# A change to a kernel

A Trainium2 kernel in Tile for eight cores. Each change is traced through the code before it is run; then its result is given, and at the end why.

## The inputs

From the reference program:

~~~python
D_MODEL = 1024
BATCH = 1
SEQ = 512
DEPTH = 2
GRID_W = 64
CTX_LEN = 256
EPS = 1e-6
N_Q_HEADS = 8
N_KV_HEADS = 2
HEAD_DIM = 64
Q_PER_KV = N_Q_HEADS // N_KV_HEADS
ATTN_WIDTH = N_Q_HEADS * HEAD_DIM
KV_WIDTH = N_KV_HEADS * HEAD_DIM
Q_BLOCK = 128
ROPE_THETA = 10000.0
POOL_WINDOWS = (2, 4, 8, 16)
POOL_GROUP = 128
POOL_WIDTH = POOL_GROUP * len(POOL_WINDOWS)
SG_GROUPS = 4
SG_GROUP_WIDTH = 128
SG_CHUNK = 128
SG_WIDTH = SG_GROUPS * SG_GROUP_WIDTH
CONV_WIDTH = 512
CONV_K = 3
EVEN_IN = ATTN_WIDTH + 2 * KV_WIDTH + POOL_WIDTH
ODD_IN = 2 * SG_WIDTH + 3 * CONV_WIDTH
MIX_WIDTH = ATTN_WIDTH + POOL_WIDTH
N_GROUPS = 4
EXPERTS_PER_GROUP = 4
N_EXPERTS = N_GROUPS * EXPERTS_PER_GROUP
TOP_K = 2
D_EXPERT = 256
kernel_name = 'hybrid_diffusion_attn_pool_sgmlp_conv_hmoe'
~~~

The reference program's inputs, by name, type and shape, before any split over the cores:

~~~text
x: bfloat16 [1, 512, 1024]
c: bfloat16 [1, 1024]
ctx: bfloat16 [1, 256, 1024]
c_ctx: bfloat16 [1024]
mod_w: bfloat16 [2, 1024, 6144]
mod_b: bfloat16 [2, 6144]
norm1_g: bfloat16 [2, 1024]
norm2_g: bfloat16 [2, 1024]
even_w_in: bfloat16 [1, 1024, 1280]
q_gain: bfloat16 [1, 64]
k_gain: bfloat16 [1, 64]
pool_w: bfloat16 [1, 4, 128, 128]
pool_scale: bfloat16 [1, 512]
even_w_out: bfloat16 [1, 1024, 1024]
odd_w_in: bfloat16 [1, 1024, 2560]
sg_gain: bfloat16 [1, 4, 128]
sg_w: bfloat16 [1, 4, 128, 128]
sg_b: bfloat16 [1, 4, 128]
conv_w: bfloat16 [1, 3, 1, 512]
odd_w_out: bfloat16 [1, 1024, 1024]
router_g_w: bfloat16 [2, 1024, 4]
router_g_b: bfloat16 [2, 4]
router_e_w: bfloat16 [2, 1024, 16]
router_e_b: bfloat16 [2, 16]
w_gate: bfloat16 [2, 16, 1024, 256]
w_up: bfloat16 [2, 16, 1024, 256]
w_down: bfloat16 [2, 16, 256, 1024]
~~~

## The kernel

This version passes the check below. Parts that the changes do not touch are left out, as marked.

~~~python
import numpy as np
import ml_dtypes
import concourse.bass as bass
from concourse import mybir
from concourse.kernels.custom_comms import mesh
AF = mybir.ActivationFunctionType
ALU = mybir.AluOpType
AX = mybir.AxisListType
BF = mybir.dt.bfloat16
F32 = mybir.dt.float32
G = [list(range(8))]
EPS = 1e-6
LNEXP = "natural_log_exp_and_others"
# ... lines 14 to 22 left out
def _consts():
    ident = np.eye(128)
    bd = np.kron(np.eye(2), np.full((64, 64), 1.0 / 64))
# ... lines 26 to 35 left out
    ones = np.ones((128, 128))
    cb = np.concatenate([ident, bd, rot, ones_d, e, ones], axis=1).astype(ml_dtypes.bfloat16)
# ... lines 38 to 47 left out
    for r in range(8):
        tok = 64 * r - 8 + np.arange(80)
        pool[r, :80] = (tok >= 0) & (tok < 512)
        for g, w in enumerate((2, 4, 8, 16)):
            t = 64 * r + np.arange(64)
            lo = np.clip(t - w // 2, 0, 512)
            hi = np.clip(t + w - w // 2, 0, 512)
# ... lines 55 to 60 left out
def kernel(tc, ins, outs):
    nc = tc.nc
    V, S, P, T, SY = nc.vector, nc.scalar, nc.gpsimd, nc.tensor, nc.sync
# ... lines 64 to 70 left out
    def sb(name, bufs=1):
        cm = tc.sbuf_pool(name=name, bufs=bufs)
        return cm
    with sb("main") as mp, nc.allow_low_precision("bf16 intermediates"), nc.allow_non_contiguous_dma("small tables"):
        S.preload_act_table_set(LNEXP)
        pid = SY.partition_id()
        pidA = S.partition_id()
        pidP = P.partition_id()
        pidV = V.partition_id()
        def tile(shape, dt, name, bufs=None):
            if name[:2] in ("e0", "e1"):
                name = "e" + name[2:]
            return mp.tile(shape, dt, name=name, tag=name, **({} if bufs is None else {"bufs": bufs}))
# ... lines 84 to 88 left out
        RING = 13
        gates = {}
        pending_gate = []
        def gate(name):
            pending_gate.append(name)
        def open_gate(name, inst):
            for i in gates.get(name, ()):
                tc.add_manual_dep(i, inst.ins.name, mybir.DependencyInfo(mybir.DependencyClass.Sync, mybir.DependencyReason.DATA), reason="weights behind an exchange")
        def wload(out_ap, in_ap):
            i = SY.dma_start(out=out_ap, in_=in_ap).ins
            if len(chain) >= DEPTH:
                tc.add_manual_dep(i, chain[-DEPTH].name, mybir.DependencyInfo(mybir.DependencyClass.Sync, mybir.DependencyReason.DATA), reason="bounded DMA queue")
            chain.append(i)
            while pending_gate:
                gates.setdefault(pending_gate.pop(), []).append(i)
        def wload_k(out_t, in_ap, n=2):
            src = in_ap.rearrange("(k p) n -> p k n", p=128)
            for k in range(0, 8, n):
                wload(out_t[:, k : k + n, :], src[:, k : k + n, :])
        def wslot(name, k=8):
            return mp.tile([128, k, 4096 // k], BF, name=name, tag="wring", bufs=RING)
# ... lines 110 to 117 stand in the diff
        cb = tile([128, 768], BF, "cb")
        SY.dma_start(out=cb[:], in_=cb_d[:, :])
        ident, bd, rotm, ones_d, emat, ones = (cb[:, 128 * i : 128 * (i + 1)] for i in range(6))
        mwA = mp.tile([128, 8, 256], BF, name="mwA", tag="e_hT")
        wload_k(mwA, ins["mod_w"][0, :, bass.ds(pid * 256, 256)], 4)
        vt2 = tile([96, 128], BF, "vt2")
        SY.dma_start(out=vt2[:], in_=ins["mod_b"].rearrange("l (k p) -> (l k) p", p=128))
        vt3 = tile([54, 128], BF, "vt3")
        SY.dma_start(out=vt3[0:16, :], in_=ins["norm1_g"].rearrange("l (k p) -> (l k) p", p=128))
        SY.dma_start(out=vt3[16:32, :], in_=ins["norm2_g"].rearrange("l (k p) -> (l k) p", p=128))
        for i, nm in ((0, "q_gain"), (1, "k_gain")):
            SY.dma_start(out=vt3[32 + i : 33 + i, :].rearrange("a (h d) -> a h d", h=2), in_=ins[nm][0:1, :].unsqueeze(1).to_broadcast([1, 2, 64]))
        SY.dma_start(out=vt3[34:38, :], in_=ins["pool_scale"].rearrange("l (k p) -> (l k) p", p=128))
        SY.dma_start(out=vt3[38:50, :], in_=ins["conv_w"][0, :, 0, :].rearrange("w (k p) -> (w k) p", p=128))
        wi = ins["even_w_in"][0]
# ... lines 133 to 135 left out
        SY.dma_start(out=rope[:], in_=rope_d[bass.ds(pid, 1), :, :].rearrange("a p n -> (a p) n"))
        wq = wslot("wq")
        wload_k(wq, wi[:, 0:512])
# ... lines 139 to 141 left out
        SY.dma_start(out=ptab[:], in_=pool_d[bass.ds(pid, 1), :].to_broadcast([128, 336]))
        poolw = tile([128, 4, 128], BF, "poolw")
        SY.dma_start(out=poolw[:], in_=ins["pool_w"][0].rearrange("g c d -> c g d"))
        gate("kv")
        mwB = wslot("mwB")
        wload_k(mwB, ins["mod_w"][0, :, bass.ds(pid * 512 + 2048, 512)])
        wo0p, wo0a = wslot("wo0p", 4), wslot("wo0a", 4)
        wo = ins["even_w_out"][0]
        for j in range(4):
            wload(wo0p[:, j, :], wo[512 + 128 * j : 640 + 128 * j, :])
        for hf in range(2):
            wload(wo0a[64 * hf : 64 * hf + 64, :, :], wo[256 * hf : 256 * hf + 256, :].rearrange("(k p) n -> p k n", p=64))
        wo0 = [wo0a[:, i, :] for i in range(4)] + [wo0p[:, i, :] for i in range(4)]
# ... lines 155 to 165 left out
        def load_moe(l):
# ... lines 167 to 173 left out
            for e in range(2):
                for m in range(2):
                    wload(d[:, 2 * e + m, :], ins["w_down"][l, e, 128 * m : 128 * m + 128, :])
            wg.append(g[:].rearrange("p (e k) n -> p e k n", e=2))
            wu.append(u[:].rearrange("p (e k) n -> p e k n", e=2))
            wd.append(d[:].rearrange("p (e m) n -> p e m n", e=2))
        load_moe(0)
        mwL = []
        for hf in range(2):
            t_ = mp.tile([128, 8, 384], BF, name=f"mwL{hf}", tag="wring", bufs=RING)
            wload_k(t_, ins["mod_w"][1, :, bass.ds(pid * 768 + 384 * hf, 384)], 4)
            mwL.append(t_)
        sgw = tile([64, 4, 128], BF, "sgw")
        SY.dma_start(out=sgw[:], in_=ins["sg_w"][0, :, bass.ds((pid % 2) * 64, 64), :].rearrange("g p q -> p g q"))
        sgb = tile([1, 4, 64], BF, "sgb")
        SY.dma_start(out=sgb[:], in_=ins["sg_b"][0:1, :, bass.ds((pid % 2) * 64, 64)])
        sgg = tile([64, 512], BF, "sgg")
        SY.dma_start(out=sgg[:], in_=ins["sg_gain"][0:1].rearrange("a g c -> a (g c)").to_broadcast([64, 512]))
        w1 = ins["odd_w_in"][0]
        wi1 = {}
        for lo in (512, 1024, 2048, 0, 1536):
            wi1[lo] = wslot(f"wi1_{lo}")
            if lo == 0:
                for q in range(4):
                    gate(f"a2a0{q}")
                    wload(wi1[lo][:, 2 * q : 2 * q + 2, :], w1[256 * q : 256 * q + 256, lo : lo + 512].rearrange("(k p) n -> p k n", p=128))
            else:
                wload_k(wi1[lo], w1[:, lo : lo + 512])
        wo1 = []
        for hf in range(2):
            t_ = wslot(f"wo1_{hf}", 4)
# ... lines 205 to 210 stand in the diff
        V.memset(epst[:], EPS)
        mxz = tile([128, 4, 64], BF, "mxz")
        P.memset(mxz[:], 0.0)
        zr = tile([128, 10, 4, 2], F32, "zr")
        P.memset(zr[:], 0.0)
        z = tile([128, 4, 66], F32, "z")
        P.memset(z[:], 0.0)
        vs = tile([128, 6, 2, 65], BF, "vs")
        P.memset(vs[:], 1.0)
        kvall = tile([128, 2, 8, 96], BF, "kvall")
        mAr = tile([128, 8, 4], F32, "mAr")
        rcv = {"B": tile([128, 8, 4], F32, "rcvB"), "L": tile([128, 8, 6], F32, "rcvL")}
        cc_open = []
        def cc_begin(outs_, n):
            if cc_open:
                cc_open.pop().__exit__(None, None, None)
            cm = tc.collective(replica_groups=G, shared_outs=outs_, sems=n)
            cc = cm.__enter__()
            cc_open.append(cm)
            return cc, list(cc.sems)
        def xch(ccs, out_ap, in_ap, pattern="R P f -> S P R f", a2a=False):
            cc, free = ccs
            sem = free.pop(0)
            kw = {"rearrange" if a2a else "repeat": pattern}
            inc = cc.remote_dma_broadcast_einops(out_ap, in_ap, remote_sem=sem, **kw)
            cc.wait_inc(sem, inc, acquire=[out_ap])
        ccA = cc_begin([mAr[:], kvall[:], rcv["B"][:]], 3)
        pp = tc.psum_pool(name="ps", bufs=1)
        pspool = pp.__enter__()
        def bank(tag, shape, dt, name):
# ... lines 241 to 246 stand in the diff
        def bt(ap, n=8):
            return ap.unsqueeze(2).to_broadcast([128, n, 64])
        xT = tile([128, 8, 64], F32, "xT")
        mix0 = tile([128, 8, 64], BF, "mix0")
        mod1 = tile([128, 2, 16], F32, "mod1")
        mB = tile([128, 32], F32, "mB")
# ... lines 253 to 259 stand in the diff
        ce = tile([128, 16], F32, "ce")
        S.activation(out=ce[:], in_=ct[:], func=AF.Exp, scale=-1.0)
        V.tensor_scalar_add(out=ce[:], in0=ce[:], scalar1=1.0)
        V.reciprocal(out=ce[:], in_=ce[:])
        sc = tile([128, 16], BF, "sc")
        V.tensor_mul(out=sc[:], in0=ct[:], in1=ce[:])
        scv = sc[:].rearrange("p (v k) -> p k v", v=2)
        xn = mp.tile([112, 1024], BF, name="xn", tag="e_yr1")
        ss = tile([112, 1], F32, "ss")
        S.activation(out=xn[:], in_=xr[:], func=AF.Square, scale=1.0 / 32.0, accum_out=ss[:])
# ... lines 270 to 311 stand in the diff
            for k in range(8):
                T.matmul(ps[:, 0:32], lhsT=wkv[:, k, c0 : c0 + 128], rhs=aC[:, k, :], start=False, stop=k == 7, skip_group_check=True)
        kg, qg = vc[:, 33:34], vc[:, 32:33]
        k_sq = tile([128, 96], BF, "k_sq")
# ... lines 316 to 322 stand in the diff
        k_l1 = tile([128, 96], F32, "k_l1")
        rsqrt(k_l1[:], prk[:, 0, 0:96], k_l0[:])
        t1 = tile([128, 64], F32, "k_t1")
        t2 = tile([128, 64], F32, "k_t2")
        V.scalar_tensor_tensor(out=t1[:], in0=psk[:, 32:96], scalar=kg, in1=cos, op0=ALU.mult, op1=ALU.mult)
        V.tensor_mul(out=t2[:], in0=prk[:, 1, 0:64], in1=sin)
        V.tensor_add(out=t1[:], in0=t1[:], in1=t2[:])
        S.copy(out=kvT[:, 1, :], in_=psvv[:])
# ... lines 331 to 361 stand in the diff
                T.matmul(psp[:, g, 64:80], lhsT=wp[:, k, 128 * g : 128 * g + 128], rhs=aH[:, k, :], start=False, stop=k == 7, skip_group_check=True)
# ... lines 363 to 369 stand in the diff
        s2 = tile([128, 4, 80], F32, "s2")
        s4 = tile([128, 3, 80], F32, "s4")
        s8 = tile([128, 2, 80], F32, "s8")
        s16 = tile([128, 1, 80], F32, "s16")
        P.tensor_add(out=s2[:, :, 1:79], in0=pm[:, :, 0:78], in1=pm[:, :, 1:79])
        P.tensor_add(out=s4[:, :, 2:78], in0=s2[:, 1:4, 1:77], in1=s2[:, 1:4, 3:79])
        P.tensor_add(out=s8[:, :, 4:76], in0=s4[:, 1:3, 2:74], in1=s4[:, 1:3, 6:78])
        P.tensor_add(out=s16[:, :, 8:72], in0=s8[:, 1:2, 4:68], in1=s8[:, 1:2, 12:76])
        dd = tile([128, 4, 64], F32, "dd")
        db = tile([128, 4, 64], BF, "db")
# ... lines 380 to 443 stand in the diff
            for j, (t_, c0_) in enumerate(w):
                for k in range(8):
                    T.matmul(ps[:, j : j + 1], lhsT=t_[:, k, c0_ : c0_ + 128], rhs=sc[:, k : k + 1], start=k == 0, stop=k == 7)
            snd = tile([128, n], F32, "snd" + key)
            V.tensor_copy(out=snd[:], in_=ps[:])
# ... lines 449 to 461 stand in the diff
                for i, m in enumerate(ms):
                    T.matmul(ps[:, k, :], lhsT=w[m][:, 128 * k : 128 * k + 128], rhs=mix[:, m, :], start=k + i == 0, stop=False, skip_group_check=True)
            return ps
        def proj_rest(ps, w, mix, ms, h, g, name):
            tmp = tile([128, 8, 64], F32, "o_tmp")
            hn = tile([128, 8, 64], F32, name)
            for hf in range(2):
                c = slice(4 * hf, 4 * hf + 4)
                for k in range(4 * hf, 4 * hf + 4):
                    for i, m in enumerate(ms):
                        T.matmul(ps[:, k, :], lhsT=w[m][:, 128 * k : 128 * k + 128], rhs=mix[:, m, :], start=False, stop=i == len(ms) - 1, skip_group_check=True)
            for hf in range(2):
                c = slice(4 * hf, 4 * hf + 4)
                V.tensor_mul(out=tmp[:, c], in0=ps[:, c], in1=bt(g[:, c], 4))
                V.tensor_add(out=hn[:, c], in0=tmp[:, c], in1=h[:, c])
            return hn
        class Norm:
            def __init__(self, A, B, tag):
                self.A, self.B = A, B
                self.sq = tile([128, 8, 64], BF, "n_sq")
                self.hA = tile([128, 8, 64], F32, "n_hA")
                self.ps = bank(tag, [128, 64], F32, "n_ps")
            def stats(self, h, lo, hi):
                S.activation(out=self.sq[:, lo:hi], in_=h[:, lo:hi], func=AF.Square)
                for k in range(lo, hi):
                    T.matmul(self.ps[:], lhsT=ones_d, rhs=self.sq[:, k, :], start=k == 0, stop=k == 7)
            def scale(self, h, lo, hi):
                V.tensor_mul(out=self.hA[:, lo:hi], in0=h[:, lo:hi], in1=bt(self.A[:, lo:hi], hi - lo))
            def finish(self, sent=None):
                l0 = tile([128, 64], F32, "n_l0")
                l1 = tile([128, 64], F32, "n_l1")
                rsqrt(l1[:], self.ps[:], l0[:])
                t = tile([128, 8, 64], BF, "n_t")
                for hf in range(2):
                    c = slice(4 * hf, 4 * hf + 4)
                    V.tensor_mul(out=self.hA[:, c], in0=self.hA[:, c], in1=l1[:].unsqueeze(1).to_broadcast([128, 4, 64]))
                    self.last = V.tensor_add(out=t[:, c], in0=self.hA[:, c], in1=bt(self.B[:, c], 4))
                    if sent is not None:
                        sent(hf, t)
                return t
        def moe_buffers(l):
# ... lines 503 to 529 stand in the diff
            V.memset(ep[:], -1e30)
            V.tensor_copy(out=gp[:, 0:4], in_=pl[:, 0:4])
            g8 = tile([64, 8], F32, "e_g8")
# ... lines 533 to 537 left out
            S.activation(out=ge[:], in_=gp[:, 0:4], func=AF.Exp, bias=gm[:], accum_out=gs[:])
# ... lines 539 to 541 left out
            V.tensor_mul(out=em[:], in0=pl[:, 4:20].rearrange("p (g e) -> p g e", g=4), in1=goh[:].unsqueeze(2).to_broadcast([64, 4, 4]))
            V.tensor_reduce(out=ep[:, 0:4], in_=em[:].rearrange("p g e -> p e g"), axis=AX.X, op=ALU.add)
# ... lines 544 to 548 left out
            S.activation(out=ee[:], in_=ep[:, 0:4], func=AF.Exp, bias=nme[:])
            S.preload_act_table_set(SILU)
            we = tile([64, 4], F32, "e_we")
            ws = tile([64, 1], F32, "e_ws")
            V.scalar_tensor_tensor(out=we[:], in0=ep[:, 0:4], scalar=e8[:, 1:2], in1=ee[:], op0=ALU.is_ge, op1=ALU.mult, accum_out=ws[:])
            V.tensor_mul(out=ws[:], in0=ws[:], in1=gs[:])
            V.reciprocal(out=ws[:], in_=ws[:])
# ... lines 556 to 568 stand in the diff
                sg = tile([128, 512], BF, "e_sg", bufs=2)
# ... lines 570 to 575 stand in the diff
            gu(0, 1, 1)
            act(0, 1)
            gu(1, 0, 0)
            gu(1, 0, 1)
            bcast(1)
            act(1, 0)
# ... lines 582 to 606 stand in the diff
            down(0, (0, 1, 2))
            down(0, (3,))
            send(0)
            down(1, (0, 1, 2, 3))
            send(1)
            down(2, (0, 1, 2, 3))
            send(2)
# ... lines 614 to 628 stand in the diff
        h2 = tile([128, 8, 64], F32, "h2")
        nrm2 = []
        def piece0(q, pq):
            if q == 0:
                mod_add(mL, 48, "L")
                for c0, v0 in ((8, 8), (32, 24)):
                    V.scalar_tensor_tensor(out=mL[:, c0 : c0 + 8], in0=mL[:, c0 : c0 + 8], scalar=1.0, in1=vc[:, v0 : v0 + 8], op0=ALU.add, op1=ALU.mult)
                nrm2.append(Norm(mL[:, 8:16], mL[:, 0:8], "W"))
            for i in range(2):
# ... lines 638 to 656 stand in the diff
            for j in range(4):
# ... lines 658 to 668 stand in the diff
            c = slice(128 * g, 128 * g + 128)
            S.activation(out=vsq[:, c], in_=pv[:, c], func=AF.Square, scale=128.0 ** -0.5, accum_out=vms[:, g : g + 1])
        pvg = tile([64, 512], F32, "pvg")
        V.tensor_mul(out=pvg[:], in0=pv[:], in1=sgg[:])
        vl0 = tile([64, 4], F32, "vl0")
        vl1 = tile([64, 4], F32, "vl1")
        rsqrt(vl1[:], vms[:], vl0[:])
        hx = tile([128, 4, 64], F32, "hx")
        S.copy(out=hx[:], in_=phx)
# ... lines 678 to 684 stand in the diff
        V.tensor_copy(out=ze[:, :, 0:1], in_=z[:, :, 1:2])
        V.tensor_copy(out=ze[:, :, 1:2], in_=z[:, :, 64:65])
        xch(c2, zr[:, 1:9].rearrange("p r a b -> p r (a b)"), ze[:].rearrange("p a b -> p (a b)"))
# ... lines 688 to 743 stand in the diff
~~~

## The check

Each version is built for the chip and then run in the instruction-level simulator with its race detector on. The run must end, and the outputs must be finite and agree with the reference within bounds. A version can fail by a data race, a semaphore race, a deadlock, NaN or inf, wrong values, a read of memory that it has not written, or a refusal by the build. The simulator fills memory that was never written with NaN and refuses most reads of bytes that still belong to an earlier tile. Tile gives a tile its slot at its first write; tiles of one tag take their slots in the order in which the code first writes them, while other ready work may be reordered; a deadlock over slots is found when the kernel is built.

## Change 1, to the kernel above

~~~diff
--- before.py
+++ after.py
@@ -110,8 +110,8 @@
         xr = mp.tile([112, 1024], BF, name="xr", tag="e_yr0")
         S.dma_start(out=xr[0:64, :], in_=ins["x"][0, bass.ds(pidA * 64, 64), :])
         S.dma_start(out=xr[64:96, :], in_=ins["ctx"][0])
-        S.dma_start(out=xr[96:104, :], in_=ins["x"][0, bass.ds(((pidA + 1) % 8) * 64, 8), :])
-        S.dma_start(out=xr[104:112, :], in_=ins["x"][0, bass.ds(((pidA + 7) % 8) * 64 + 56, 8), :])
+        P.dma_start(out=xr[96:104, :], in_=ins["x"][0, bass.ds(((pidP + 1) % 8) * 64, 8), :])
+        P.dma_start(out=xr[104:112, :], in_=ins["x"][0, bass.ds(((pidP + 7) % 8) * 64 + 56, 8), :])
         vt1 = tile([16, 128], BF, "vt1")
         SY.dma_start(out=vt1[0:8, :], in_=ins["c"][0].rearrange("(k p) -> k p", p=128))
         SY.dma_start(out=vt1[8:16, :], in_=ins["c_ctx"][:].rearrange("(k p) -> k p", p=128))
@@ -205,6 +205,7 @@
             for j in range(4):
                 wload(t_[:, j, :], ins["odd_w_out"][0, 512 * hf + 128 * j : 512 * hf + 128 * j + 128, :])
                 wo1.append(t_[:, j, :])
+        gate("vn")
         load_router(1)
         load_moe(1)
         epst = tile([128, 1], F32, "epst")
@@ -241,6 +242,10 @@
             return pspool.tile(shape, dt, name=name, tag=tag)
         def pair(tag, name):
             return pspool.tile([128, 2, 512], F32, name=name, tag=tag)
+        def warm(n):
+            wt = bank("W", [128, 512], F32, "warm")
+            for _ in range(n):
+                T.matmul(wt[:], lhsT=ident, rhs=cb[:, 0:512], start=True, stop=True)
         def rsqrt(out_ap, in_ap, tmp_ap):
             S.activation(out=tmp_ap, in_=in_ap, func=AF.Ln, bias=epst[0 : in_ap.shape[0], :])
             S.activation(out=out_ap, in_=tmp_ap, func=AF.Exp, scale=-0.5)
@@ -253,7 +258,7 @@
         mL = tile([128, 48], F32, "mL")
         vb = tile([128, 96], F32, "vb")
         vc = tile([128, 50], F32, "vc")
-        pst = bank("s0", [128, 16], BF, "pst")
+        pst = bank("s2", [128, 16], BF, "pst")
         T.transpose(pst[:], vt1[:], ident[0:16, 0:16])
         ct = tile([128, 16], F32, "ct")
         V.tensor_copy(out=ct[:], in_=pst[:])
@@ -270,42 +275,46 @@
         rs0 = tile([112, 1], F32, "rs0")
         rs = tile([112, 1], F32, "rs")
         rsqrt(rs[:], ss[:], rs0[:])
-        V.tensor_scalar_mul(out=xn[:], in0=xr[:], scalar1=rs[:])
-        psm = bank("s1", [128, 2, 2], F32, "psm")
+        psv2 = bank("d0", [128, 96], BF, "psv2")
+        psv3 = bank("d1", [128, 50], BF, "psv3")
+        psm = bank("s2", [128, 2, 2], F32, "psm")
         for j in range(2):
             for k in range(8):
                 T.matmul(psm[:, j, :], lhsT=mwA[:, k, 128 * j : 128 * j + 128], rhs=scv[:, k, :], start=k == 0, stop=k == 7)
         mAs = tile([128, 4], F32, "mAs")
         V.tensor_copy(out=mAs[:], in_=psm[:].rearrange("p a b -> p (a b)"))
         xch(ccA, mAr[:], mAs[:])
-        pxn = bank("s2", [128, 8, 112], BF, "pxn")
-        for k in range(8):
-            T.transpose(pxn[:, k, :], xn[:, 128 * k : 128 * k + 128], ident[0:112, 0:112])
-        psv2 = bank("s0", [128, 96], BF, "psv2")
         T.transpose(psv2[:], vt2[:], ident[0:96, 0:96])
         V.tensor_copy(out=vb[:], in_=psv2[:])
-        psv3 = bank("s1", [128, 50], BF, "psv3")
         T.transpose(psv3[:], vt3[0:50, :], ident[0:50, 0:50])
         V.tensor_copy(out=vc[:], in_=psv3[:])
+        V.tensor_scalar_mul(out=xn[:], in0=xr[:], scalar1=rs[:])
+        pxo = bank("d2", [128, 8, 64], BF, "pxo")
+        pxc = bank("s2", [128, 8, 48], BF, "pxc")
+        for k in range(8):
+            T.transpose(pxo[:, k, :], xn[0:64, 128 * k : 128 * k + 128], ident[0:64, 0:64])
+        for k in range(8):
+            T.transpose(pxc[:, k, :], xn[64:112, 128 * k : 128 * k + 128], ident[64:112, 64:112])
         V.tensor_add(out=mod1[:], in0=mAr[:].rearrange("p r (t v) -> p v (r t)", v=2), in1=vb[:, 0:16].unsqueeze(1).to_broadcast([128, 2, 16]))
         V.scalar_tensor_tensor(out=mod1[:, :, 8:16], in0=mod1[:, :, 8:16], scalar=1.0, in1=vc[:, 0:8].unsqueeze(1).to_broadcast([128, 2, 8]), op0=ALU.add, op1=ALU.mult)
         aO = tile([128, 8, 64], BF, "aO")
         aC = tile([128, 8, 32], BF, "aC")
         aH = tile([128, 8, 16], BF, "aH")
-        def modulate(eng, dst, k, lo, hi, v):
-            if eng is S:
-                S.activation(out=dst[:, k, :], in_=pxn[:, k, lo:hi], func=AF.Identity, scale=mod1[:, v, 8 + k : 9 + k], bias=mod1[:, v, k : k + 1])
-            else:
-                V.tensor_scalar(out=dst[:, k, :], in0=pxn[:, k, lo:hi], scalar1=mod1[:, v, 8 + k : 9 + k], scalar2=mod1[:, v, k : k + 1], op0=ALU.mult, op1=ALU.add)
-        for k in range(8):
-            modulate(V, aO, k, 0, 64, 0)
-            modulate(S, aC, k, 64, 96, 1)
+        aO32 = tile([128, 8, 64], F32, "aO32")
+        for lo in (0, 4):
+            c = slice(lo, lo + 4)
+            V.tensor_mul(out=aO32[:, c], in0=pxo[:, c], in1=bt(mod1[:, 0, 8 + lo : 12 + lo], 4))
+            V.tensor_add(out=aO[:, c], in0=aO32[:, c], in1=bt(mod1[:, 0, lo : lo + 4], 4))
+        def modulate(dst, lo, hi, v):
+            for k in range(8):
+                S.activation(out=dst[:, k, :], in_=pxc[:, k, lo:hi], func=AF.Identity, scale=mod1[:, v, 8 + k : 9 + k], bias=mod1[:, v, k : k + 1])
+        modulate(aC, 0, 32, 1)
         kvT = tile([128, 2, 96], BF, "kvT")
         qT = tile([128, 4, 64], BF, "qT")
         pm = tile([128, 4, 80], F32, "pm")
         cos, sin = rope[:, 0:64], rope[:, 64:128]
-        psk = bank("s0", [128, 96], F32, "psk")
-        psvv = bank("s1", [128, 96], F32, "psvv")
+        psk = bank("d0", [128, 96], F32, "psk")
+        psvv = bank("d1", [128, 96], F32, "psvv")
         for ps, c0 in ((psk, 0), (psvv, 128)):
             for k in range(8):
                 T.matmul(ps[:, 32:96], lhsT=wkv[:, k, c0 : c0 + 128], rhs=aO[:, k, :], start=k == 0, stop=k == 7, skip_group_check=True)
@@ -316,7 +325,7 @@
         S.activation(out=k_sq[:], in_=psk[:], func=AF.Square)
         gk = tile([128, 64], BF, "gk")
         V.tensor_scalar_mul(out=gk[:], in0=psk[:, 32:96], scalar1=kg)
-        prk = pair("d0", "prk")
+        prk = pair("d2", "prk")
         T.matmul(prk[:, 0, 0:96], lhsT=bd, rhs=k_sq[:], start=True, stop=True)
         T.matmul(prk[:, 1, 0:64], lhsT=rotm, rhs=gk[:], start=True, stop=True)
         k_l0 = tile([128, 96], F32, "k_l0")
@@ -331,31 +340,77 @@
         V.scalar_tensor_tensor(out=kvT[:, 0, 0:32], in0=psk[:, 0:32], scalar=kg, in1=k_l1[:, 0:32], op0=ALU.mult, op1=ALU.mult)
         open_gate("kv", V.tensor_mul(out=kvT[:, 0, 32:96], in0=t1[:], in1=k_l1[:, 32:96]))
         xch(ccA, kvall[:], kvT[:], "R P a f -> S P a R f")
-        psq = bank("s2", [128, 4, 64], F32, "psq")
-        for j in range(4):
-            for k in range(8):
-                for h in range(2):
-                    c0 = 256 * h + 64 * j
-                    T.matmul(psq[64 * h : 64 * h + 64, j, :], lhsT=wq[:, k, c0 : c0 + 64], rhs=aO[:, k, :], start=k == 0, stop=k == 7)
-        for k in range(8):
-            modulate(S, aH, k, 96, 112, 0)
+        psq = [bank(tg, [128, 2, 64], F32, "psq") for tg in ("W", "s2")]
         q_sq = tile([128, 4, 64], BF, "q_sq")
-        S.activation(out=q_sq[:], in_=psq[:], func=AF.Square)
         gq = tile([128, 4, 64], BF, "gq")
-        V.tensor_scalar_mul(out=gq[:], in0=psq[:], scalar1=qg)
-        prq = pair("d1", "prq")
-        T.matmul(prq[:, 0, 0:256], lhsT=bd, rhs=q_sq[:].rearrange("p a b -> p (a b)"), start=True, stop=True)
-        T.matmul(prq[:, 1, 0:256], lhsT=rotm, rhs=gq[:].rearrange("p a b -> p (a b)"), start=True, stop=True)
         q_l0 = tile([128, 256], F32, "q_l0")
         q_l1 = tile([128, 256], F32, "q_l1")
-        rsqrt(q_l1[:], prq[:, 0, 0:256], q_l0[:])
         q1 = tile([128, 4, 64], F32, "q_t1")
         q2 = tile([128, 4, 64], F32, "q_t2")
-        V.scalar_tensor_tensor(out=q1[:], in0=psq[:], scalar=qg, in1=cos.unsqueeze(1).to_broadcast([128, 4, 64]), op0=ALU.mult, op1=ALU.mult)
-        V.tensor_mul(out=q2[:], in0=prq[:, 1, 0:256].rearrange("p (a b) -> p a b", a=4), in1=sin.unsqueeze(1).to_broadcast([128, 4, 64]))
-        V.tensor_add(out=q1[:], in0=q1[:], in1=q2[:])
-        V.tensor_mul(out=qT[:].rearrange("p a b -> p (a b)"), in0=q1[:].rearrange("p a b -> p (a b)"), in1=q_l1[:])
-        psp = bank("s0", [128, 4, 80], F32, "psp")
+        fl = lambda ap: ap.rearrange("p a b -> p (a b)")
+        prq = []
+        for hq in range(2):
+            for j in range(2):
+                for k in range(8):
+                    for h in range(2):
+                        c0 = 256 * h + 64 * (2 * hq + j)
+                        T.matmul(psq[hq][64 * h : 64 * h + 64, j, :], lhsT=wq[:, k, c0 : c0 + 64], rhs=aO[:, k, :], start=k == 0, stop=k == 7)
+        for hq in range(2):
+            c = slice(2 * hq, 2 * hq + 2)
+            f = slice(128 * hq, 128 * hq + 128)
+            S.activation(out=q_sq[:, c], in_=psq[hq][:], func=AF.Square)
+            V.tensor_scalar_mul(out=gq[:, c], in0=psq[hq][:], scalar1=qg)
+            V.scalar_tensor_tensor(out=q1[:, c], in0=psq[hq][:], scalar=qg, in1=cos.unsqueeze(1).to_broadcast([128, 2, 64]), op0=ALU.mult, op1=ALU.mult)
+            pr = pair(f"d{hq}", "prq")
+            T.matmul(pr[:, 0, 0:128], lhsT=bd, rhs=fl(q_sq[:, c]), start=True, stop=True)
+            T.matmul(pr[:, 1, 0:128], lhsT=rotm, rhs=fl(gq[:, c]), start=True, stop=True)
+            rsqrt(q_l1[:, f], pr[:, 0, 0:128], q_l0[:, f])
+            V.tensor_mul(out=q2[:, c], in0=pr[:, 1, 0:128].rearrange("p (a b) -> p a b", a=2), in1=sin.unsqueeze(1).to_broadcast([128, 2, 64]))
+            V.tensor_add(out=q1[:, c], in0=q1[:, c], in1=q2[:, c])
+            V.tensor_mul(out=fl(qT[:, c]), in0=fl(q1[:, c]), in1=q_l1[:, f])
+        modulate(aH, 32, 48, 0)
+        nm = tile([128, 2, 128], BF, "nm")
+        pT = tile([128, 4, 768], BF, "pT")
+        on = tile([128, 2, 2, 64], BF, "on")
+        kflat = kvall[:, 0].rearrange("p r t -> p (r t)")
+        vflat = kvall[:, 1].rearrange("p r t -> p (r t)")
+        qflat = qT[:].rearrange("p a b -> p (a b)")
+        stt = {}
+        def blk(b):
+            half, kv = b // 2, b % 2
+            return half, slice(64 * kv, 64 * kv + 64), slice(128 * half, 128 * half + 128)
+        def at_S(b):
+            half, rows, q_ = blk(b)
+            pss = pair(f"d{b % 3}", "pss")
+            T.matmul(pss[:, 0, :], lhsT=qflat[rows, q_], rhs=kflat[rows, 0:512], start=True, stop=True)
+            T.matmul(pss[:, 1, 0:256], lhsT=qflat[rows, q_], rhs=kflat[rows, 512:768], start=True, stop=True)
+            V.tensor_reduce(out=mxz[:, b, 0:1], in_=fl(pss[:])[:, 0:768], axis=AX.X, op=ALU.max, negate=True)
+            stt[b] = pss
+        def at_M(b):
+            half, rows, q_ = blk(b)
+            mx = stt[b][rows, 1, 384:512]
+            T.matmul(mx, lhsT=mxz[:, b, :], rhs=ident, start=True, stop=True)
+            S.copy(out=nm[rows, half, :], in_=mx)
+        def at_T(b):
+            half, rows, q_ = blk(b)
+            pT_ = fl(stt[b][:])
+            for t in range(6):
+                T.matmul(pT_[:, 128 * t : 128 * t + 128], lhsT=kflat[rows, 128 * t : 128 * t + 128], rhs=qflat[rows, q_], start=t % 4 == 0, stop=False, skip_group_check=True)
+            for lo, n in ((0, 4), (512, 2)):
+                T.matmul(pT_[:, lo : lo + 128 * n].rearrange("p (n q) -> p n q", n=n), lhsT=emat[rows, :], rhs=nm[rows, half : half + 1, :].to_broadcast([64, n, 128]), start=False, stop=True, skip_group_check=True)
+            S.activation(out=pT[:, b, :], in_=pT_[:, 0:768], func=AF.Exp, scale=0.125)
+        def at_V(b, po):
+            half, rows, q_ = blk(b)
+            for t in range(6):
+                T.matmul(po[:, half, b % 2, :], lhsT=pT[:, b, 128 * t : 128 * t + 128], rhs=vs[:, t, b % 2, :], start=t == 0, stop=t == 5)
+        def at_N(half, po):
+            rc = tile([128, 2, 1], F32, f"rc{half}")
+            V.reciprocal(out=rc[:], in_=po[:, half, :, 64:65])
+            V.tensor_mul(out=on[:, half], in0=po[:, half, :, 0:64], in1=rc[:].to_broadcast([128, 2, 64]))
+            pot_ = bank("W", [128, 128], BF, "pot_")
+            T.transpose(pot_[:], on[:, half].rearrange("p v d -> p (v d)"), ident)
+            V.tensor_copy(out=mix0[:, 2 * half : 2 * half + 2, :], in_=pot_[:].rearrange("p (a b) -> p a b", a=2))
+        psp = bank("W", [128, 4, 80], F32, "psp")
         for g in range(4):
             for k in range(8):
                 T.matmul(psp[:, g, 0:64], lhsT=wp[:, k, 128 * g : 128 * g + 128], rhs=aO[:, k, :], start=g + k == 0, stop=k == 7, skip_group_check=True)
@@ -363,7 +418,7 @@
         mask = ptab[:, 0:80]
         V.tensor_mul(out=pm[:, :, 8:80], in0=psp[:, :, 0:72], in1=mask[:, 8:80].unsqueeze(1).to_broadcast([128, 4, 72]))
         V.tensor_mul(out=pm[:, :, 0:8], in0=psp[:, :, 72:80], in1=mask[:, 0:8].unsqueeze(1).to_broadcast([128, 4, 8]))
-        pxr = bank("s1", [128, 8, 64], BF, "pxr")
+        pxr = bank("s2", [128, 8, 64], BF, "pxr")
         for k in range(8):
             T.transpose(pxr[:, k, :], xr[0:64, 128 * k : 128 * k + 128], ident[0:64, 0:64])
         S.copy(out=xT[:], in_=pxr[:])
@@ -380,64 +435,26 @@
         for g, s_ in enumerate((s2, s4, s8, s16)):
             P.tensor_mul(out=dd[:, g, :], in0=s_[:, 0, 8:72], in1=ptab[:, 80 + 64 * g : 144 + 64 * g])
         P.tensor_sub(out=db[:], in0=dd[:], in1=pm[:, :, 8:72])
-        nm = tile([128, 2, 128], BF, "nm")
-        pT = tile([128, 4, 768], BF, "pT")
-        on = tile([128, 2, 2, 64], BF, "on")
-        kflat = kvall[:, 0].rearrange("p r t -> p (r t)")
-        vflat = kvall[:, 1].rearrange("p r t -> p (r t)")
-        qflat = qT[:].rearrange("p a b -> p (a b)")
-        stt = {}
-        def blk(b):
-            half, kv = b // 2, b % 2
-            return half, slice(64 * kv, 64 * kv + 64), slice(128 * half, 128 * half + 128)
-        def at_S(b):
-            half, rows, q_ = blk(b)
-            pss = pair(f"d{b % 2}", "pss")
-            T.matmul(pss[:, 0, :], lhsT=qflat[rows, q_], rhs=kflat[rows, 0:512], start=True, stop=True)
-            T.matmul(pss[:, 1, 0:256], lhsT=qflat[rows, q_], rhs=kflat[rows, 512:768], start=True, stop=True)
-            V.tensor_reduce(out=mxz[:, b, 0:1], in_=pss[:].rearrange("p a b -> p (a b)")[:, 0:768], axis=AX.X, op=ALU.max, negate=True)
-            stt[b] = pss
-        def at_T(b):
-            half, rows, q_ = blk(b)
-            pa, pb_ = bank("s0", [128, 4, 128], F32, "psTa"), bank("s1", [128, 2, 128], F32, "psTb")
-            for t in range(6):
-                o = pa[:, t, :] if t < 4 else pb_[:, t - 4, :]
-                T.matmul(o, lhsT=kflat[rows, 128 * t : 128 * t + 128], rhs=qflat[rows, q_], start=t % 4 == 0, stop=False, skip_group_check=True)
-            mx = stt[b][rows, 1, 384:512]
-            T.matmul(mx, lhsT=mxz[:, b, :], rhs=ident, start=True, stop=True)
-            S.copy(out=nm[rows, half, :], in_=mx)
-            for o, n in ((pa, 4), (pb_, 2)):
-                T.matmul(o[:], lhsT=emat[rows, :], rhs=nm[rows, half : half + 1, :].to_broadcast([64, n, 128]), start=False, stop=True, skip_group_check=True)
-            S.activation(out=pT[:, b, 0:512], in_=pa[:].rearrange("p a b -> p (a b)"), func=AF.Exp, scale=0.125)
-            S.activation(out=pT[:, b, 512:768], in_=pb_[:].rearrange("p a b -> p (a b)"), func=AF.Exp, scale=0.125)
-        def at_V(b, po):
-            half, rows, q_ = blk(b)
-            for t in range(6):
-                T.matmul(po[:, half, b % 2, :], lhsT=pT[:, b, 128 * t : 128 * t + 128], rhs=vs[:, t, b % 2, :], start=t == 0, stop=t == 5)
-        def at_N(half, po):
-            rc = tile([128, 2, 1], F32, f"rc{half}")
-            V.reciprocal(out=rc[:], in_=po[:, half, :, 64:65])
-            V.tensor_mul(out=on[:, half], in0=po[:, half, :, 0:64], in1=rc[:].to_broadcast([128, 2, 64]))
-            pot_ = bank("W", [128, 128], BF, "pot_")
-            T.transpose(pot_[:], on[:, half].rearrange("p v d -> p (v d)"), ident)
-            V.tensor_copy(out=mix0[:, 2 * half : 2 * half + 2, :], in_=pot_[:].rearrange("p (a b) -> p a b", a=2))
         at_S(0)
         at_S(1)
+        at_S(2)
         psvt = bank("W", [128, 6, 128], BF, "psvt")
         for t in range(6):
             T.transpose(psvt[:, t, :], vflat[:, 128 * t : 128 * t + 128], ident)
         S.copy(out=vs[:, :, :, 0:64], in_=psvt[:].rearrange("p t (v d) -> p t v d", v=2))
+        at_M(0)
+        at_M(1)
+        at_T(0)
         po = bank("s2", [128, 2, 2, 65], F32, "po")
-        at_T(0)
-        at_S(2)
         at_T(1)
+        at_M(2)
         at_V(0, po)
         at_S(3)
         at_T(2)
         at_V(1, po)
+        at_M(3)
+        at_N(0, po)
         at_T(3)
-        at_V(2, po)
-        at_N(0, po)
         def mod_piece(w, dst, boff, key, ccs, tag):
             n = len(w)
             ps = bank(tag, [128, n], F32, "psmo" + key)
@@ -449,13 +466,12 @@
             xch(ccs, rcv[key][:], snd[:])
         def mod_add(dst, boff, key):
             V.tensor_add(out=dst[:], in0=rcv[key][:].rearrange("p r f -> p (r f)"), in1=vb[:, boff : boff + dst.shape[1]])
-        ppl = pair("d0", "ppl")
+        at_V(2, po)
+        ppl = pair("d1", "ppl")
         for g in range(4):
             T.matmul(ppl[:, 0, 64 * g : 64 * g + 64], lhsT=poolw[:, g, :], rhs=db[:, g, :], start=True, stop=True)
         V.tensor_mul(out=mix0[:, 4:8, :], in0=ppl[:, 0, 0:256].rearrange("p (a b) -> p a b", a=4), in1=vc[:, 34:38].unsqueeze(2).to_broadcast([128, 4, 64]))
-        mod_piece([(mwB, 128 * j) for j in range(4)], mB, 16, "B", ccA, "s0")
-        at_V(3, po)
-        at_N(1, po)
+        mod_piece([(mwB, 128 * j) for j in range(4)], mB, 16, "B", ccA, "W")
         def proj_first(w, mix, ms, tag, name):
             ps = bank(tag, [128, 8, 64], F32, name)
             for k in range(8):
@@ -503,27 +519,27 @@
             tall = tile([128, 2, 8, 4, 64], BF, "e_tall")
             cT = tile([16, 8, 64], BF, "e_cT")
             yr = [tile([128, 8, 2, 64], BF, f"e_yr{q}") for q in range(4)]
-            ccs = cc_begin([tall[:].rearrange("p a r k t -> p (a r k t)"), cT[:]] + [y[:] for y in yr] + ([rcv["L"][:]] if l == 0 else []), 8 if l == 0 else 7)
-            return tall, cT, yr, ccs
-        def moe(l, h, nrm, buf, piece):
-            tall, cT, yr, ccs = buf
+            oas = [] if l == 0 else [mp.tile([64, 8, 512], BF, name=f"oa{hf}", tag="wring", bufs=RING) for hf in range(2)]
+            ccs = cc_begin([o[:] for o in oas] + [tall[:].rearrange("p a r k t -> p (a r k t)"), cT[:]] + [y[:] for y in yr] + ([rcv["L"][:]] if l == 0 else []), 8 if l == 0 else 11)
+            return tall, cT, yr, ccs, oas
+        def moe(l, h, nrm, buf, piece, after):
+            tall, cT, yr, ccs, oas = buf
             cb2 = tile([128, 2, 512], BF, "e_cb2")
             hT = tile([128, 2, 2, 512], BF, "e_hT")
             t = nrm.finish(lambda hf, t_: xch(ccs, tall[:, hf].rearrange("p r k t -> p r (k t)"), t_[:, 4 * hf : 4 * hf + 4, :].rearrange("p k t -> p (k t)")))
             open_gate(f"t{l}", nrm.last)
-            pl = bank("s2", [64, 20], F32, "pl")
+            pl = bank("W", [64, 20], F32, "pl")
             for k in range(8):
                 T.matmul(pl[:], lhsT=t[:, k, :], rhs=rw[:, l, k, :], start=k == 0, stop=False)
             T.matmul(pl[:], lhsT=ones[0:1, 0:64], rhs=rb[:, l, :], start=False, stop=True)
             pgu = {}
             def gu(e, m, hf):
                 if hf == 0:
-                    pgu[e, m] = pair(f"d{m}", "pgu")
+                    pgu[e, m] = pair(f"d{(2 * e + m) % 3}", "pgu")
                 for i, w in enumerate((wg, wu)):
                     for k in range(4 * hf, 4 * hf + 4):
                         T.matmul(pgu[e, m][:, i, :], lhsT=w[l][:, e, k, 128 * m : 128 * m + 128], rhs=tall[:, hf, :, k % 4, :], start=k == 0, stop=k == 7)
             gu(0, 0, 0)
-            gu(0, 1, 0)
             gp = tile([64, 8], F32, "e_gp")
             ep = tile([64, 8], F32, "e_ep")
             V.memset(gp[:], -1e30)
@@ -556,13 +572,13 @@
             V.tensor_scalar_mul(out=we[:], in0=we[:], scalar1=ws[:])
             comb = tile([64, 4, 4], BF, "e_comb")
             V.tensor_mul(out=comb[:], in0=goh[:].unsqueeze(2).to_broadcast([64, 4, 4]), in1=we[:].unsqueeze(1).to_broadcast([64, 4, 4]))
-            pct = bank("s1", [16, 64], BF, "pct")
+            pct = bank("W", [16, 64], BF, "pct")
             T.transpose(pct[:], comb[:].rearrange("p g e -> p (g e)"), ident[0:64, 0:64])
             cTs = tile([16, 64], BF, "e_cTs")
             V.tensor_copy(out=cTs[:], in_=pct[:])
             xch(ccs, cT[:], cTs[:])
             def bcast(e):
-                pcb = bank("s0", [128, 512], F32, "pcb")
+                pcb = bank("s2", [128, 512], F32, "pcb")
                 T.matmul(pcb[:], lhsT=sel[:, e, :], rhs=cT[:].rearrange("p r t -> p (r t)"), start=True, stop=True)
                 S.copy(out=cb2[:, e, :], in_=pcb[:])
             def act(e, m):
@@ -570,6 +586,7 @@
                 S.activation(out=sg[:], in_=pgu[e, m][:, 0, :], func=AF.Silu)
                 V.tensor_mul(out=sg[:], in0=sg[:], in1=cb2[:, e, :])
                 V.tensor_mul(out=hT[:, e, m, :], in0=pgu[e, m][:, 1, :], in1=sg[:])
+            gu(0, 1, 0)
             gu(0, 0, 1)
             bcast(0)
             act(0, 0)
@@ -582,25 +599,25 @@
             gu(1, 1, 0)
             gu(1, 1, 1)
             act(1, 1)
-            S.preload_act_table_set(LNEXP)
             if l == 0:
+                S.preload_act_table_set(LNEXP)
                 mod_piece([(mwL[j // 3], 128 * (j % 3)) for j in range(6)], mL, 48, "L", ccs, "s2")
             pyt = {}
             def down(q, parts):
                 if 0 in parts:
-                    pyt[q] = pair(f"d{q % 2}", "py")
+                    pyt[q] = pair(f"d{(q + 1) % 3}", "py")
                 for i in range(2):
                     k = 2 * q + i
                     for p_ in parts:
                         T.matmul(pyt[q][:, i, :], lhsT=wd[l][:, p_ // 2, p_ % 2, 128 * k : 128 * k + 128], rhs=hT[:, p_ // 2, p_ % 2, :], start=p_ == 0, stop=p_ == 3)
             def send(q):
                 ys = tile([128, 8, 2, 64], BF, "e_ys", bufs=2)
-                S.copy(out=ys[:, :, 0, :], in_=pyt[q][:, 0, :].rearrange("p (s t) -> p s t", s=8))
-                yi = V.tensor_copy(out=ys[:, :, 1, :], in_=pyt[q][:, 1, :].rearrange("p (s t) -> p s t", s=8))
+                o, i_ = ys[:].rearrange("p s k t -> p k s t"), pyt[q][:].rearrange("p k (s t) -> p k s t", s=8)
+                yi = S.copy(out=o, in_=i_) if q % 3 == 0 else V.tensor_copy(out=o, in_=i_)
                 open_gate(f"a2a{l}{q}", yi)
                 xch(ccs, yr[q][:].rearrange("p r k t -> p r (k t)"), ys[:].rearrange("p r k t -> p r (k t)"), "R P S F -> S P R F", a2a=True)
             def recv(q):
-                pq = bank(f"s{q % 2}", [128, 2, 64], F32, "pq")
+                pq = bank("s2", [128, 2, 64], F32, "pq")
                 for r in range(8):
                     T.matmul(pq[:].rearrange("p k t -> p (k t)"), lhsT=ident, rhs=yr[q][:, r].rearrange("p k t -> p (k t)"), start=r == 0, stop=r == 7)
                 piece(q, pq)
@@ -614,15 +631,18 @@
             recv(0)
             down(3, (0, 1, 2, 3))
             send(3)
-            recv(1)
-            recv(2)
-            recv(3)
-        ps = proj_first(wo0, mix0, (4, 5, 6, 7), "s0", "o0")
+            for q in range(4):
+                if q:
+                    recv(q)
+                after(q)
+        ps = proj_first(wo0, mix0, (4, 5, 6, 7), "d2", "o0")
+        at_V(3, po)
+        at_N(1, po)
         mod_add(mB, 16, "B")
         V.scalar_tensor_tensor(out=mB[:, 16:24], in0=mB[:, 16:24], scalar=1.0, in1=vc[:, 16:24], op0=ALU.add, op1=ALU.mult)
         h1 = proj_rest(ps, wo0, mix0, (0, 1, 2, 3), xT, mB[:, 0:8], "h1")
         buf = moe_buffers(0)
-        nrm = Norm(mB[:, 16:24], mB[:, 8:16], "s1")
+        nrm = Norm(mB[:, 16:24], mB[:, 8:16], "s2")
         nrm.stats(h1, 0, 4)
         nrm.stats(h1, 4, 8)
         nrm.scale(h1, 0, 8)
@@ -638,19 +658,20 @@
                 k = 2 * q + i
                 V.scalar_tensor_tensor(out=h2[:, k, :], in0=pq[:, i, :], scalar=mB[:, 24 + k : 25 + k], in1=h1[:, k, :], op0=ALU.mult, op1=ALU.add)
             nrm2[0].scale(h2, 2 * q, 2 * q + 2)
+        def after0(q):
             nrm2[0].stats(h2, 2 * q, 2 * q + 2)
-        moe(0, h1, nrm, buf, piece0)
+        moe(0, h1, nrm, buf, piece0, after0)
         vnr = mp.tile([64, 8, 512], BF, name="vnr", tag="e_tall")
         c2 = cc_begin([vnr[:], zr[:]], 2)
         mix1 = tile([128, 8, 64], BF, "mix1")
-        psg = bank("s2", [64, 2, 4, 64], BF, "psg")
+        psg = bank("d0", [64, 2, 4, 64], BF, "psg")
         sgT = tile([64, 2, 4, 64], BF, "sgT")
         for s_ in range(2):
             for g in range(4):
                 T.transpose(psg[:, s_, g, :], sgw[:, g, 64 * s_ : 64 * s_ + 64], ident[0:64, 0:64])
         a = nrm2[0].finish()
         V.tensor_copy(out=sgT[:], in_=psg[:])
-        pv = bank("s0", [64, 512], F32, "pv")
+        pv = bank("d2", [64, 512], F32, "pv")
         for k in range(8):
             T.matmul(pv[:], lhsT=a[:, k, :], rhs=wi1[512][:, k, :], start=k == 0, stop=k == 7)
         def proj4(off, out_ap):
@@ -658,11 +679,13 @@
                 for k in range(8):
                     T.matmul(out_ap[:, 64 * j : 64 * j + 64], lhsT=wi1[off][:, k, 128 * j : 128 * j + 128], rhs=a[:, k, :], start=k == 0, stop=k == 7)
             return out_ap.rearrange("p (a b) -> p a b", a=4)
-        phc, pub = pair("d0", "phc"), pair("d1", "pub")
+        phc, pub = pair("d1", "phc"), pair("d0", "pub")
         phx = proj4(1024, phc[:, 0, 0:256])
         pcg = proj4(2048, phc[:, 1, 0:256])
         pbg = proj4(1536, pub[:, 0, 0:256])
         pu = proj4(0, pub[:, 1, 0:256])
+        pss = bank("s2", [128, 4, 64], F32, "psS")
+        T.matmul(pss[:], lhsT=ones[0:1, :], rhs=sgb[:], start=True, stop=False, skip_group_check=True)
         vsq = tile([64, 512], BF, "vsq")
         vms = tile([64, 4], F32, "vms")
         for g in range(4):
@@ -678,7 +701,8 @@
         vn = tile([64, 512], BF, "vn")
         for g in range(4):
             c = slice(128 * g, 128 * g + 128)
-            V.tensor_scalar_mul(out=vn[:, c], in0=pvg[:, c], scalar1=vl1[:, g : g + 1])
+            vi = V.tensor_scalar_mul(out=vn[:, c], in0=pvg[:, c], scalar1=vl1[:, g : g + 1])
+        open_gate("vn", vi)
         xch(c2, vnr[:], vn[:])
         V.tensor_mul(out=z[:, :, 1:65], in0=pcg, in1=hx[:])
         ze = tile([128, 4, 2], F32, "ze")
@@ -688,56 +712,49 @@
         cw = [vc[:, 38 + 4 * w : 42 + 4 * w] for w in range(3)]
         zc = tile([128, 4, 64], F32, "zc")
         zt = tile([128, 4, 64], F32, "zt")
-        P.tensor_mul(out=zc[:], in0=z[:, :, 1:65], in1=bt(cw[1], 4))
-        P.tensor_mul(out=zt[:], in0=z[:, :, 0:64], in1=bt(cw[0], 4))
-        P.tensor_add(out=zc[:], in0=zc[:], in1=zt[:])
-        P.tensor_mul(out=zt[:], in0=z[:, :, 2:66], in1=bt(cw[2], 4))
-        P.tensor_add(out=zc[:], in0=zc[:], in1=zt[:])
+        V.tensor_mul(out=zc[:], in0=z[:, :, 1:65], in1=bt(cw[1], 4))
+        V.tensor_mul(out=zt[:], in0=z[:, :, 0:64], in1=bt(cw[0], 4))
+        V.tensor_add(out=zc[:], in0=zc[:], in1=zt[:])
+        V.tensor_mul(out=zt[:], in0=z[:, :, 2:66], in1=bt(cw[2], 4))
+        V.tensor_add(out=zc[:], in0=zc[:], in1=zt[:])
         u = tile([128, 4, 64], F32, "u")
         S.copy(out=u[:], in_=pu)
+        vp = mp.tile([64, 2, 512], BF, name="vp", tag="e_yr3")
+        V.tensor_copy(out=vp[:], in_=vnr[:, bass.ds((pidV // 2) * 2, 2), :])
         zh = tile([128, 4, 2], F32, "zh")
         V.tensor_mul(out=zh[:, :, 0:1], in0=zr[:, bass.ds(pidV, 1), :, 1:2].rearrange("p a k b -> p (a k) b"), in1=cw[0].unsqueeze(2))
         V.tensor_mul(out=zh[:, :, 1:2], in0=zr[:, bass.ds(pidV + 2, 1), :, 0:1].rearrange("p a k b -> p (a k) b"), in1=cw[2].unsqueeze(2))
-        vp = mp.tile([64, 2, 512], BF, name="vp", tag="e_yr3")
-        V.tensor_copy(out=vp[:], in_=vnr[:, bass.ds((pidV // 2) * 2, 2), :])
         V.tensor_add(out=zc[:, :, 0:1], in0=zc[:, :, 0:1], in1=zh[:, :, 0:1])
         V.tensor_add(out=zc[:, :, 63:64], in0=zc[:, :, 63:64], in1=zh[:, :, 1:2])
         V.tensor_mul(out=mix1[:, 4:8, :], in0=pbg, in1=zc[:])
-        pss = bank("s1", [128, 4, 64], F32, "psS")
         for g in range(4):
             for s_ in range(2):
-                T.matmul(pss[:, g, :], lhsT=vp[:, s_, 128 * g : 128 * g + 128], rhs=sgT[:, s_, g, :], start=s_ == 0, stop=False)
-            T.matmul(pss[:, g, :], lhsT=ones[0:1, :], rhs=sgb[:, g, :], start=False, stop=True)
+                T.matmul(pss[:, g, :], lhsT=vp[:, s_, 128 * g : 128 * g + 128], rhs=sgT[:, s_, g, :], start=False, stop=s_ == 1, skip_group_check=True)
         V.tensor_mul(out=mix1[:, 0:4, :], in0=pss[:], in1=u[:])
-        ps = proj_first(wo1, mix1, (4, 5, 6, 7), "s0", "o1")
+        ps = proj_first(wo1, mix1, (4, 5, 6, 7), "d2", "o1")
         h3 = proj_rest(ps, wo1, mix1, (0, 1, 2, 3), h2, mL[:, 16:24], "h3")
         buf = moe_buffers(1)
         nrm = Norm(mL[:, 32:40], mL[:, 24:32], "W")
         nrm.stats(h3, 0, 4)
         nrm.stats(h3, 4, 8)
         nrm.scale(h3, 0, 8)
-        fin = []
+        hbs = {}
         def piece1(q, pq):
-            if q == 0:
-                fin.append(1)
-            hb = tile([128, 2, 64], BF, "hb", bufs=2)
+            hbs[q] = tile([128, 2, 64], BF, "hb", bufs=2)
             for i in range(2):
                 k = 2 * q + i
-                V.scalar_tensor_tensor(out=hb[:, i, :], in0=pq[:, i, :], scalar=mL[:, 40 + k : 41 + k], in1=h3[:, k, :], op0=ALU.mult, op1=ALU.add)
-            pot = bank("s2" if q % 2 else "W", [64, 2, 128], BF, "pot")
+                V.scalar_tensor_tensor(out=hbs[q][:, i, :], in0=pq[:, i, :], scalar=mL[:, 40 + k : 41 + k], in1=h3[:, k, :], op0=ALU.mult, op1=ALU.add)
+        def after1(q):
+            ccs, oas = buf[3], buf[4]
+            pot = bank("W", [64, 2, 128], BF, "pot")
             for i in range(2):
-                T.transpose(pot[:, i, :], hb[:, i, :], ident)
+                T.transpose(pot[:, i, :], hbs[q][:, i, :], ident)
             ot = tile([64, 256], BF, f"ot{q}")
             S.copy(out=ot[:], in_=pot[:].rearrange("p a b -> p (a b)"))
-            ots.append(ot)
-        ots = []
-        moe(1, h3, nrm, buf, piece1)
-        oas = [mp.tile([64, 8, 512], BF, name=f"oa{hf}", tag="wring", bufs=RING) for hf in range(2)]
-        c4 = cc_begin([o[:] for o in oas], 4)
-        for q in range(4):
             oa = oas[q // 2][:, :, 256 * (q % 2) : 256 * (q % 2) + 256]
-            xch(c4, oa, ots[q][:])
+            xch(ccs, oa, ot[:])
             SY.dma_start(out=out[0].rearrange("(r p) d -> p r d", r=8)[:, :, 256 * q : 256 * q + 256], in_=oa)
+        moe(1, h3, nrm, buf, piece1, after1)
         cc_open.pop().__exit__(None, None, None)
         pp.__exit__(None, None, None)
         sp_order.__exit__(None, None, None)
~~~

### Trace

1. The hunks, in order.
 - Two halo loads into `xr[96:112]` go from S to P, indexed by `pidP`.
 - `gate("vn")` goes before `load_router(1)`.
 - `warm` is defined.
 - `pst` goes to s2. `psv2`/`psv3` go to d0/d1, `psm` to s2. `pxn` splits into `pxo` (d2) and `pxc` (s2). `aO32` is new. `psk`/`psvv` go to d0/d1, `prk` to d2.
 - `psq` splits over W and s2, and the query work runs in halves.
 - Attention moves earlier as text. `at_M` is separate, `at_T` writes into the score pair, and `at_V(3)`/`at_N(1)` move later.
 - `ppl` goes to d1, `psmoB` to W.
 - MoE: `oas` joins the layer 1 collective with 11 semaphores. New tags, `send` as one copy, and an `after` callback.
 - Odd layer: new tags, bias matmul first in `psS`, convolution on V, `vp` earlier.
 - The output exchange moves into `after1`.

2. Halo loads. `xr[96:104]` reads rows ((pid+1)%8)*64 to +8. `xr[104:112]` reads ((pid+7)%8)*64+56; for pid 0 that is 504..511, in bounds. `pidP` is defined by `pidP = P.partition_id()`. Plain bf16 copies from the GpSimd queue are allowed; the Trainium skill ties only transpose to the hardware path. `xr` is read by Square and by the scale, both emitted later, so Tile adds the waits. Closed.

3. PSUM space. Remaining tags: W and s2 are one bank each, d0, d1, d2 are pairs: 1+1+6 = 8 banks. Every printed use of s0 and s1 is replaced. The Trainium skill's PSUM page gives eight banks per partition, so it fits exactly. `warm` is never called and adds no tile.

4. Split transposes. `T.transpose(pxc[:, k, :], xn[64:112, ...], ident[64:112, 64:112])` has both operands starting at partition 64, K=48, and the identity block is diagonal there. Output is 48 bf16 columns, even, with starts at multiples of 96 bytes, so each pair is an aligned word. `pxo` uses rows 0:64 in d2, `pxc` rows 64:112 in s2. Would different row tiles share a bank? No, they are different banks. Columns 0:32 of `pxc` are xn rows 64:96 (context), 32:48 are rows 96:112 (halo); the calls `modulate(aC, 0, 32, 1)` and `modulate(aH, 32, 48, 0)` match. `aO32` multiplies one PSUM input by a broadcast of `mod1` columns 8..15 and adds 0..7, the same affine as before.

5. Slot order of s2 early: `pst`, `psm`, `pxc`, `psq[1]`, `pxr`, `po`. Question: `psq[1]` needs the slot of `pxc`, yet `modulate(aH, 32, 48, 0)`, a reader of `pxc`, stands after the readers of `psq[1]`. Is that a cycle? The aH activations depend only on `pxc` and `mod1`. They are ready while `q_sq` of half 1 is not, since its matmuls are not placed. Ready work may be placed first, so S runs aH, `pxc` is released, and `psq[1]` is written. No data edge runs from `psq[1]` to aH. No cycle.

6. d tags early. d0: `psv2`, `psk`, `prq` half 0, `pss` 0, `pss` 3. d1: `psv3`, `psvv`, `prq` half 1, `pss` 1, `ppl`. d2: `pxo`, `prk`, `pss` 2, `o0`. W: `psq[0]`, `psp`, `psvt`, `pot_`, `psmoB`, `pot_`. Each tile's last reader precedes the next tile's first write in the text: `at_S(3)` follows `at_T(0)`, `ppl` follows `at_T(1)`, `o0` follows `at_T(2)`. `po` is read by `at_N(1)` before the layer 0 norm takes s2.

7. Query halves. Half 1, j=1, h=1: c0 = 256+64*3 = 448, the last 64 columns of 512. `f` and `c` cover 128 flat elements each. The two h outputs lie in different quadrants, so their interleaved groups do not clear each other.

8. `at_M`/`at_T` share the pair. Scores fill columns 0:768; `mx` is bank 1, columns 384:512, beyond the 256 score columns used there. `at_M` needs `mxz`, hence the reduce has finished with the scores before anything is overwritten. In `at_T`, t=0 starts bank 0 and t=4 starts bank 1; t=1,2,3,5 find clear bits and overwrite; the `emat` matmuls add on set bits. Could t=4's clear spoil `mx`? Only bits are cleared, not data, and the columns of t=4 and t=5, 512:768, do not meet 896:1024. The `S.copy` reading `mx` shares a bank with t=4's write; Tile orders same-bank pairs of two engines, so the write waits for the copy. `at_M` uses all 128 rows and comes before t=4 through that copy, so no row-tile overlap arises for kv=1. `at_M(b)` precedes `at_T(b)` for all four blocks, and `nm[rows, half]` has four distinct places.

9. Values of `po`. Each `at_V` group ends before the next starts in its bank, so a later `start` clears only finished groups. `mix0[:, 2:4]` is written by `at_N(1)` before `proj_rest` reads it; `proj_first` reads only 4:8.

10. MoE tags. `pgu`: (0,0) d0, (0,1) d1, (1,0) d2, (1,1) d0. `gu(1,1,0)` stands after `act(0,0)`. `down` q=0..3 takes d1, d2, d0, d1, each after the matching `act` or `send(0)`. s2 runs `pcb`, `pcb`, `psmoL`, then `pq`, each drained before the next. W runs `pl`, `pct`, then `nrm2`'s sums from `after0(0)` to `finish`, with no other W tile between. `piece0(0)` creates `nrm2` before `after0(0)`. `send` permutes both views to [128, 2, 8, 64]; element (k, s, t) goes to ys[s, k, t], as before.

11. Semaphores. Layer 1: 2 for `tall`, 1 for `cT`, 4 for `yr`, 4 for output = 11. Layer 0: 2+1+4+1 = 8. Both match the counts, and `free.pop(0)` gives each exchange its own.

12. `oas` in wring before MoE 1. At that point only the three layer 1 expert tiles can still be needed among the late ring tiles; everything through `wo1` has had its last reader placed. With 13 slots, two are obtainable. They stand in `shared_outs`, so peers write only after the collective opens. `buf[3], buf[4]` are the pair and list returned.

13. Gate "vn". It attaches to the next `wload`, at latest in `load_moe(1)`. The opener is the last `vn` multiply, which needs `wi1[512]`, queued earlier, and `sgg`, earlier too. Does anything before `vn` need a load behind the gate? Layer 1 experts and router are read only in `moe(1)`. No cycle shows; `load_router` itself is left out.

14. `psS`. `T.matmul(pss[:], lhsT=ones[0:1, :], rhs=sgb[:], start=True, ...)` writes all 256 columns and sets their bits; the later eight matmuls use `start=False` and add. The tile owns s2 until the product is read, so no other start clears it. `psg` is copied out before `pub` takes d0; `pv` in d2 is read before `o1`.

15. Convolution on V has the same operands and order. `hb` has two slots and `hbs[q]` is read in `after1(q)` before q+2 is written. The skipped LNEXP load in layer 1 leaves only S copies afterwards, and copy is in every set. Space grows by `aO32`, 2 KiB; the total cannot be formed.

16. No fault was found. The riskiest new access is `at_T` writing over the pair that holds `mx`; it closes with `S.copy(out=nm[rows, half, :], in_=mx)` and bank-level ordering. What remains is the left-out router load and the space total. The forecast is a pass.

Verdict before the run: it passes the check (chance of passing: 80 in 100).

### Result

The version deadlocked.

~~~text
concourse.bass_interp.DeadlockException: Deadlock detected!
Tile psq_418 (needed by I-457, InstMatmult from kernel.py::357) is waiting for a slot of tag 's2' of pool 'ps' (bufs=1); all of that tag's slots are held by pxc_324.
If the tiles on a line above must be live at the same time, raise bufs= for their tag or give some of them another tag.
Core 0, ins I-181, InstDMACopy from kernel.py::98 deadlocked waiting for instruction I-870, InstTensorTensor from kernel.py::514 to complete in instruction I-181
Core 0, ins I-182, InstDMACopy from kernel.py::98 deadlocked waiting for instruction I-181, InstDMACopy from kernel.py::98 to start in instruction I-182
Core 0, ins I-183, InstDMACopy from kernel.py::98 deadlocked waiting for instruction I-182, InstDMACopy from kernel.py::98 to start in instruction I-183
Core 0, ins I-189, InstDMACopy from kernel.py::98 deadlocked waiting for instruction I-186, InstDMACopy from kernels/tile_own_f1fdf
~~~

## Trying a fix

Tile `psq_418` is `psq[1]`: its first matmul, I-457 at line 357, wants the one `s2` slot, which `pxc_324` holds until every reader of `pxc` has run. Its last readers are the eight activations of `modulate(aH, 32, 48, 0)`. Change 1 puts that call after both query halves. On ScalarE it thus stands behind the half 1 `Square`, which reads `psq[1]`; if that engine's order stays as written, likely here, the wait closes a cycle. Step 5 relied on reordering to break it. I-181 waits for I-870, the norm's `self.last` add at line 514, and later loads queue behind it: consequences. The message is cut after I-189. While both tiles share `s2`, a repair must finish reading `pxc` before `psq[1]` is needed; moving the one call keeps the bank plan. No other printed tag shows this inversion.

~~~diff
--- before.py
+++ after.py
@@ -341,4 +341,5 @@
         open_gate("kv", V.tensor_mul(out=kvT[:, 0, 32:96], in0=t1[:], in1=k_l1[:, 32:96]))
         xch(ccA, kvall[:], kvT[:], "R P a f -> S P a R f")
+        modulate(aH, 32, 48, 0)
         psq = [bank(tg, [128, 2, 64], F32, "psq") for tg in ("W", "s2")]
         q_sq = tile([128, 4, 64], BF, "q_sq")
@@ -369,5 +370,4 @@
             V.tensor_add(out=q1[:, c], in0=q1[:, c], in1=q2[:, c])
             V.tensor_mul(out=fl(qT[:, c]), in0=fl(q1[:, c]), in1=q_l1[:, f])
-        modulate(aH, 32, 48, 0)
         nm = tile([128, 2, 128], BF, "nm")
         pT = tile([128, 4, 768], BF, "pT")
~~~

With the call ahead of `psq`, all readers of `pxc` need only `pxc` and `mod1`, and none stands behind a reader of `psq[1]`, so the `s2` slot is released in either scheduling order. The values of `aH` do not change, and no tile or byte is added. The remaining risk is a second fault that the deadlock hid, such as the early `oas` slots, the `vn` gate beside the left-out `load_router`, or a race in the moved output exchange. Chance of passing: 77 in 100.

The patched version passed the check.

The run confirms that with every read of `pxc` written ahead of `psq` the deadlock is gone, and that the faults feared in the forecast do not show in the check; the patched version was not run on a chip. It does not prove that S keeps its written order. The patch cures the fault for the check. It gives up the late place of the halo activations, now ahead of both halves' Square on S.

## Why change 1 failed

The rule that decides is that a one-slot tag passes on only after every access to the earlier tile, its last read included. It comes from how Tile frees a slot.

That S kept its written order is borne out by the pass but not shown directly. The older kernel supports it: there `psq` also followed `pxn` in s2, but `modulate(S, aH, k, 96, 112, 0)` stood before the Square, so nothing on S ahead of it needed `psq`.

On a chip. The build stops while the instructions are being ordered, so no program exists and nothing reaches a chip.

The trace in hindsight. Step 5 went wrong. It listed the s2 order, asked exactly the right question, and closed it with "Ready work may be placed first, so S runs aH". That took for granted that eight activations would overtake an S instruction written ahead of them. "No data edge" was checked; the order of writing on S was not.

The removed lines showed the difference: the change reversed the aH activations and the Square while keeping the shared tag. The patched version puts the activations first again.

Step 6 applied the safer test, that each last reader precede the next first write in the text, to the d and W tags. The same test on s2 fails at `pxc` and `psq[1]`. Step 16 ranked `at_T` as the riskiest access when step 5 held the fault. The trace named no fault at all, so the forecast of a pass in step 16 was false too.

To carry over. When a change moves the last read of a tile in a one-slot tag past the first use of that tag's next tile, check whether that read sits, on its own engine, behind an instruction that needs the next tile, directly or through work that another engine has queued behind the next tile's writes. Do not count on the scheduler to lift it out.
